# A change to a kernel

A Trainium2 kernel in Tile. Each change is traced through the code before it is run; then its result is given, and at the end why.

## The inputs

From the reference program:

~~~python
D_MODEL = 1024
BATCH = 1
SEQ = 1024
DEPTH = 1
DEC_BATCH = 1
DEC_SEQ = 1024
PAST_LEN = 128
N_META = 16
GRID_W = 64
HEAD_DIM = 64
N_Q_HEADS = 8
N_KV_HEADS = 2
ATTN_WIDTH = N_Q_HEADS * HEAD_DIM
KV_WIDTH = N_KV_HEADS * HEAD_DIM
LRU_WIDTH = D_MODEL - ATTN_WIDTH
LRU_BLOCKS = 8
LRU_BLOCK_W = LRU_WIDTH // LRU_BLOCKS
IN_WIDTH = ATTN_WIDTH + 2 * KV_WIDTH + 2 * LRU_WIDTH
CONV_W = 4
CONV_LEFT = 2
LRU_C = 8.0
ROPE_AXIS_DIM = HEAD_DIM // 2
ROPE_THETA = 10000.0
Q_BLOCK = 128
FFN_HIDDEN = -(-8 * D_MODEL // (3 * 256)) * 256
EPS = 1e-6
kernel_name = "hymba_griffin_axial_gqa_encoder"
_drawn_inputs = setup_inputs
def setup_inputs(seed: int = 0) -> dict:
    key = jax.random.key(seed)
    ks = jax.random.split(key, 24)
    f32 = jnp.float32
    nrm = lambda k, shape, scale: scale * jax.random.normal(k, shape, f32)
    gain = lambda k, shape: 1.0 + 0.02 * jax.random.normal(k, shape, f32)
    u = jax.random.uniform(ks[14], (DEPTH, 2, LRU_WIDTH), f32, minval=0.9, maxval=0.999)
    s = u ** (1.0 / LRU_C)
    lru_lam = jnp.log(s) - jnp.log1p(-s)
    return {
        "x_prompt": jax.random.normal(ks[0], (BATCH, SEQ, D_MODEL), f32),
        "x_sample": jax.random.normal(ks[1], (DEC_BATCH, DEC_SEQ, D_MODEL), f32),
        "meta_tokens": nrm(ks[2], (N_META, D_MODEL), 1.0),
        "norm_mix_g": gain(ks[3], (DEPTH, D_MODEL)),
        "w_in": nrm(ks[4], (DEPTH, D_MODEL, IN_WIDTH), D_MODEL ** -0.5),
        "q_norm_g": gain(ks[5], (DEPTH, HEAD_DIM)),
        "k_norm_g": gain(ks[6], (DEPTH, HEAD_DIM)),
        "conv_w": nrm(ks[7], (DEPTH, CONV_W, LRU_WIDTH), CONV_W ** -0.5),
        "conv_b": nrm(ks[8], (DEPTH, LRU_WIDTH), 0.01),
        "lru_w_a": nrm(ks[9], (DEPTH, 2, LRU_BLOCKS, LRU_BLOCK_W, LRU_BLOCK_W), LRU_BLOCK_W ** -0.5),
        "lru_b_a": nrm(ks[10], (DEPTH, 2, LRU_WIDTH), 0.01),
        "lru_w_x": nrm(ks[11], (DEPTH, 2, LRU_BLOCKS, LRU_BLOCK_W, LRU_BLOCK_W), LRU_BLOCK_W ** -0.5),
        "lru_b_x": nrm(ks[12], (DEPTH, 2, LRU_WIDTH), 0.01),
        "lru_lam": lru_lam,
        "attn_out_g": gain(ks[15], (DEPTH, ATTN_WIDTH)),
        "lru_out_g": gain(ks[16], (DEPTH, LRU_WIDTH)),
        "w_out": nrm(ks[17], (DEPTH, D_MODEL, D_MODEL), D_MODEL ** -0.5),
        "norm_ffn_g": gain(ks[18], (DEPTH, D_MODEL)),
        "w_gate_up": nrm(ks[19], (DEPTH, D_MODEL, 2 * FFN_HIDDEN), D_MODEL ** -0.5),
        "w_down": nrm(ks[20], (DEPTH, FFN_HIDDEN, D_MODEL), FFN_HIDDEN ** -0.5),
        "final_norm_g": gain(ks[21], (D_MODEL,)),
    }
def setup_inputs(seed=0):
    import zlib
    import numpy as np
    out = dict(_drawn_inputs(seed))
    spreads = {}
    factors = {'q_norm_g': 4.66,
     'k_norm_g': 4.675,
     'lru_b_a': 21.95,
     'lru_b_x': 8.0,
     'attn_out_g': 14.993,
     'lru_out_g': 15.025,
     'norm_ffn_g': 5.18,
     'final_norm_g': 7.489}
    for name, (base, spread) in spreads.items():
        noise = np.random.default_rng([zlib.crc32(name.encode()), seed]).standard_normal(out[name].shape)
        drawn = base * np.exp(spread * noise) if base else spread * noise
        out[name] = __import__('jax').numpy.asarray(drawn.astype(out[name].dtype))
    for name, factor in factors.items():
        out[name] = (out[name] * factor).astype(out[name].dtype)
    return out
~~~

## The kernel

This version passes the check below. Parts that the changes do not touch are left out, as marked.

~~~python
from contextlib import ExitStack
import concourse.bass as bass
import concourse.tile as tile
from concourse import mybir
from concourse._compat import with_exitstack
from concourse.masks import make_identity
F32 = mybir.dt.float32
F32R = mybir.dt.float32r
AF = mybir.ActivationFunctionType
ALU = mybir.AluOpType
AX = mybir.AxisListType
PSUM = bass.MemoryType.PSUM
P = 128
D = 1024
KD = D // P
NT = 1024
TT = NT // P
NM = 16
L = NT + NM
HD = 64
NH = 8
NKV = 2
LW = 512
CT = LW // P
# ... lines 25 to 32 left out
def hymba_kernel(ctx, tc, ins, outs, dbg=None):
    nc = tc.nc
    pe, act, dve, pool, sync = nc.tensor, nc.scalar, nc.vector, nc.gpsimd, nc.sync
    sb = ctx.enter_context(tc.tile_pool(name="sb", bufs=1))
    ctx.enter_context(tc.manual_schedule())
    def slot(tag, shape, dt=F32, name=None):
        return sb.tile(shape, dt, tag=tag, name=name or tag)
    def fv(ap):
        return ap.bitcast(F32)
    def dump(name, ap):
        if dbg is not None and name in dbg:
            sync.dma_start(out=dbg[name], in_=ap)
    idf = sb.tile([P, P], F32, name="idf")
    make_identity(nc, idf)
    ones2 = sb.tile([P, 2], F32, name="ones2")
    dve.memset(ones2, 1.0)
    onec = ones2[:, 0:1]
# ... lines 50 to 57 stand in the diff
    convb = sb.tile([P, CT], F32, name="convb")
    hb_a = sb.tile([P, 2, CT], F32, name="hb_a")
    hb_x = sb.tile([P, 2, CT], F32, name="hb_x")
    c2 = sb.tile([P, 2, CT], F32, name="c2")
    c2n = sb.tile([P, 2, CT], F32, name="c2n")
    c2d = sb.tile([P, 2, CT], F32, name="c2d")
    g_att = sb.tile([P, CT], F32, name="g_att")
    g_lru = sb.tile([P, CT], F32, name="g_lru")
    kmeta = sb.tile([NM, P], F32, name="kmeta")
# ... lines 67 to 86 stand in the diff
                for b in range(2):
                    c0 = a * 32 + b * 16
                    dve.tensor_tensor(
                        ropeS[nm][:, :, c0:c0 + 16],
                        rs[:, :, c0:c0 + 16],
# ... lines 92 to 110 stand in the diff
        dve.tensor_scalar(t, e, 2.0, None, ALU.add)
        dve.reciprocal(t, t)
        dve.tensor_tensor(t, t, e, ALU.mult)
        dve.tensor_tensor(t2, t, t, ALU.mult)
        dve.memset(acc, 1.0 / 19.0)
# ... lines 116 to 121 stand in the diff
        dve.tensor_scalar(c2, acc, -0.5 * LRU_C, None, ALU.mult)
        dve.tensor_scalar(c2n, acc, 0.5 * LRU_C, None, ALU.mult)
        dve.tensor_scalar(c2d, acc, -1.0 * LRU_C, None, ALU.mult)
    def rstd(src_ss, n, width, cols=1):
        ms = sm.tile([P, cols], F32, tag=f"ms{cols}", name="ms")
        pool.tensor_scalar(ms[:n], src_ss, 1.0 / width, EPS, ALU.mult, ALU.add)
        r = sm.tile([P, cols], F32, tag=f"rs{cols}", name="rs")
        pool.tensor_tensor(r[:n], ms[:n], negh[:n, :cols], ALU.pow)
        return r
    class WStream:
# ... lines 132 to 138 left out
        def load(self):
# ... lines 140 to 144 left out
            for dst, src in self.items[i]:
                sync.dma_start(out=raw[:, :, dst], in_=src)
            self.raw[i] = raw
        def split(self):
# ... lines 149 to 153 left out
            hi = slot(f"wh{i % 2}", [P, 4, 256], F32R, name="whi")
            lo = slot(f"wl{i % 2}", [P, 4, 256], F32R, name="wlo")
            act.copy(hi, raw)
            self.lo_eng(i).tensor_tensor(lo, raw, fv(hi), ALU.subtract)
            self.out[i] = (hi, lo)
        def prime(self, n_split=1):
            self.load()
            self.load()
            for _ in range(n_split):
                self.split()
        def take(self, i, ahead=True):
            if ahead:
                while self.n_split < min(i + 2, len(self.items)):
# ... lines 167 to 169 left out
    def wcols(w, kh, c0, n):
        return w[kh * 512:(kh + 1) * 512, c0:c0 + n].rearrange("(k p) c -> p k c", p=P)
    def mm3(out, lh, ll, rh, rl, first, last):
        pe.matmul(out, lhsT=lh, rhs=rh, start=first, stop=False)
        pe.matmul(out, lhsT=lh, rhs=rl, start=False, stop=False)
        pe.matmul(out, lhsT=ll, rhs=rh, start=False, stop=last)
        clock[0] += 3 * max(0.107, out.shape[-1] * 0.000422)
    clock = [0.0]
    tasks = []
    def pe_work(us):
        clock[0] += us
    def spawn(g, wait=0.0, front=False):
        tasks.insert(0 if front else len(tasks), [clock[0] + wait, g])
        return g
    def tick(us=0.0):
        clock[0] += us
        for e in list(tasks):
            if e[0] <= clock[0] + 1e-6:
                try:
                    e[0] = clock[0] + (next(e[1]) or 0.2)
                except StopIteration:
                    tasks.remove(e)
    def live(*gs):
        return any(e[1] is g for e in tasks for g in gs)
    def finish(*gs):
        while live(*gs):
            clock[0] = max(clock[0], min(e[0] for e in tasks))
            tick()
    def drain():
        finish(*[e[1] for e in tasks])
        if tasks:
# ... lines 201 to 204 left out
    S_Q = [f"s{i}" for i in range(4)]
    S_Z = [f"s{i}" for i in range(4, 8)]
    S_K, S_C, S_CH, S_CL, S_XIN, S_GW, S_GR = (f"s{i}" for i in range(10, 17))
    X4 = ["XH0", "XH1", "XL0", "XL1"]
    w_in = ins["w_in"][0]
    w_out = ins["w_out"][0]
    def norm_task(src, dst, g_b, n):
        ss = sm.tile([P, 1], F32, tag="ss", name="ss")
        act.activation(dst[:n], src[:n], AF.Square, accum_out=ss[:n])
        r = rstd(ss[:n], n, D)
        yield 1.5
        dve.scalar_tensor_tensor(dst[:n], src[:n], r[:n], g_b[:n], ALU.mult, ALU.mult)
    def trans_half(ps, tag, xn, xs, c0, n, hf):
        tp = ps.tile([P, 4, P], F32, tag=tag, name="tp")
        for i in range(4):
            k = hf * 4 + i
            pe.transpose(tp[:, i, :n], xn[:n, k * P:(k + 1) * P], idf[:n, :n])
            clock[0] += 0.109
        hi, lo = xs[hf][:, :, c0:c0 + n], xs[2 + hf][:, :, c0:c0 + n]
        act.copy(hi, tp[:, :, :n])
        dve.tensor_tensor(lo, tp[:, :, :n], fv(hi), ALU.subtract)
    class Trunk:
        pass
    def p1_begin(T, b):
        T.x = ins["x"][b]
        items = []
        for kh in range(2):
            items.append([(slice(0, 256), wcols(w_in, kh, 512, 256))])
        for ct in range(CT):
            for kh in range(2):
                items.append([
                    (slice(0, 128), wcols(w_in, kh, 768 + ct * P, P)),
                    (slice(128, 256), wcols(w_in, kh, 1280 + ct * P, P)),
                ])
        for qc in range(2):
            for kh in range(2):
                items.append([(slice(0, 256), wcols(w_in, kh, qc * 256, 256))])
        T.ws = WStream(items, lambda i: pool if 2 <= i < 10 else dve)
        T.xs = [slot(t, [P, 4, L], F32R, name="xs" + t) for t in X4]
# ... lines 244 to 257 stand in the diff
            while live(nx):
                yield
            if t + 1 < TT:
                nx = spawn(xnorm(T, t + 1))
            for hf in range(2):
                trans_half(ps, tag, T.xn[t], T.xs, NM + t * P, P, hf)
                yield gap
# ... lines 265 to 271 stand in the diff
        def xk(k):
# ... lines 273 to 293 stand in the diff
                C[:, :, None, :].to_broadcast([P, nt, H, HD]), ALU.mult)
            for t in range(nt):
                sl = slice(t * H * HD, (t + 1) * H * HD)
                xv = xnn[:, sl].rearrange("p (h a b c) -> p h a b c", a=2, b=2, c=16)
                sv = sq[:, sl].rearrange("p (h a b c) -> p h a b c", a=2, b=2, c=16)
                Sv = S[:, t].rearrange("p (a b c) -> p a b c", a=2, b=2)
                for bb in range(2):
# ... lines 301 to 314 stand in the diff
                kk = hf * 4 + k
                xh, xl = xk(kk)
                mm3(kp, xh[:, c0:c0 + n], xl[:, c0:c0 + n], wh[:, k, :], wl[:, k, :], kk == 0, kk == KD - 1)
        def kv_meta_post(kp):
            vs = kp[:, 128:256].rearrange("p (v d) -> p v d", v=NKV)
            act.copy(vmeta[:, :, 0:HD], vs)
            dve.tensor_tensor(vmeta[:, :, HD:P], vs, fv(vmeta[:, :, 0:HD]), ALU.subtract)
            tmp = slot(S_Z[2], [P, 512], name="ropem")
            act.copy(tmp[:NM, 256:384], kp[:, 0:128])
            act.activation(tmp[:NM, 0:128], tmp[:NM, 256:384], AF.Square)
            ss = sm.tile([P, NKV], F32, tag="ssh2", name="ssh")
            dve.tensor_reduce(ss[:NM], tmp[:NM, 0:128].rearrange("p (h d) -> p h d", d=HD), AX.X, ALU.add)
            r = rstd(ss[:NM], NM, HD, NKV)
            yield 2.0
            for v in range(NKV):
                dve.scalar_tensor_tensor(
# ... lines 331 to 369 stand in the diff
        gwr = slot(S_GR, [P, 4, P], name="gwr")
        pool.memset(gwr, 0.0)
        xin = slot(S_XIN, [P, L + 4], name="xin")
        pool.memset(xin[:, 0:2], 0.0)
        pool.memset(xin[:, L + 2:L + 3], 0.0)
        cs = slot(S_C, [P, L], name="c")
        ch = slot(S_CH, [P, L], F32R, name="ch")
        cl = slot(S_CL, [P, L], F32R, name="cl")
        gwt = slot(S_GW, [P, 2, 4, P], F32R, name="gwt")
        cnt = [0]
        def gw_load(ct):
            for e in range(2):
                for i, nm in enumerate(("lru_w_a", "lru_w_x")):
                    sync.dma_start(
                        out=gwr[e * 64:(e + 1) * 64, 2 * i:2 * i + 2, e * 64:(e + 1) * 64],
                        in_=ins[nm][0, :, 2 * ct + e].rearrange("d i j -> i d j"))
        def gate_task(ct, d, c0, c1):
            n = c1 - c0
            o = c0 if d == 0 else NT + c0
            if n == NM:
                tr = arena[:, 8192 - NM:]
# ... lines 391 to 394 left out
            for i, (dst, hb) in enumerate(((tr, hb_a), (v, hb_x))):
                gp = ps_t.tile([P, 512], F32, tag="t", name="gp")
                m = 2 * i + d
                mm3(gp[:, :n], gwt[:, 0, m, :], gwt[:, 1, m, :], ch[:, c0:c1], cl[:, c0:c1], True, True)
                act.activation(dst, gp[:, :n], AF.Tanh, scale=0.5, bias=hb[:, d, ct:ct + 1])
# ... lines 400 to 403 left out
            dve.scalar_tensor_tensor(v, v, 1.0, cs[:, c0:c1], ALU.add, ALU.mult)
            yield 2.4
            dve.scalar_tensor_tensor(w_, w_, 1.0, tr, ALU.add, ALU.mult)
        def conv_task(ct):
            act.copy(gwt[:, 0], gwr)
            pool.tensor_tensor(gwt[:, 1], gwr, fv(gwt[:, 0]), ALU.subtract)
            if ct + 1 < CT:
                gw_load(ct + 1)
            dve.tensor_scalar(cs, xin[:, 0:L], convw[:, ct, 0:1], convb[:, ct:ct + 1], ALU.mult, ALU.add)
            dve.scalar_tensor_tensor(cs, xin[:, 1:1 + L], convw[:, ct, 1:2], cs, ALU.mult, ALU.add)
            yield 1.5
            dve.scalar_tensor_tensor(cs, xin[:, 2:2 + L], convw[:, ct, 2:3], cs, ALU.mult, ALU.add)
            dve.scalar_tensor_tensor(cs, xin[:, 3:3 + L], convw[:, ct, 3:4], cs, ALU.mult, ALU.add)
# ... lines 417 to 419 left out
        def lru_task(ct):
            while ct and live(*live_g[ct - 1]):
                yield
            live_c[ct] = spawn(conv_task(ct))
            yield
            while live(live_c[ct]):
                yield
            act.copy(ch, cs)
# ... lines 428 to 430 left out
            for i, (d, c0, c1) in enumerate([(0, 0, NM), (0, NM, NM + 512), (0, NM + 512, L),
                                             (1, NM + 512, L), (1, NM, NM + 512)]):
                if ct and i == 0:
                    while live(live_f[ct - 1]):
                        yield
                if ct and i == 3:
                    while live(live_r[ct - 1]):
                        yield
                while i > 2 and live(live_g[ct][i - 2]):
                    yield
                live_g[ct].append(spawn(gate_task(ct, d, c0, c1)))
                if i:
                    yield 2.4
            while live(*live_g[ct]):
# ... lines 445 to 449 left out
            rec = sm.tile([P, NT], F32, tag="rope", name="rec", bufs=1)
            def fwd():
                dve.tensor_tensor(lv[:, sf], lv[:, sf], lw[:, sf], ALU.mult)
                dve.tensor_tensor_scan(lv[:, 0:NM], la[:, 0:NM], lv[:, 0:NM], 0.0, ALU.mult, ALU.add)
                yield 1.2
                dve.tensor_tensor_scan(rec, la[:, NM:L], lv[:, NM:L], lv[:, NM - 1:NM], ALU.mult, ALU.add)
            def rev():
# ... lines 457 to 459 left out
                dve.tensor_tensor_scan(lv[:, sr][:, ::-1], la[:, sr][:, ::-1], lv[:, sr][:, ::-1], 0.0,
                                       ALU.mult, ALU.add)
                yield 2.4
                pool.tensor_tensor(rec, rec, lv[:, sr], ALU.add)
            live_f[ct] = spawn(fwd())
            live_r[ct] = spawn(rev())
            yield
            while live(live_f[ct], live_r[ct], *live_z[ct]):
# ... lines 468 to 470 left out
        def gelu_task(ct, o, r0):
            t = z[ct][:, r0:r0 + 512]
            act.activation(t, o, AF.Square)
            dve.tensor_scalar(t, t, GELU_A, 1.0, ALU.mult, ALU.add)
            dve.tensor_tensor(t, o, t, ALU.mult)
            yield 1.8
            act.activation(t, t, AF.Tanh, scale=GELU_S)
# ... lines 478 to 486 stand in the diff
                for ai, (o, w0, c0, c1) in enumerate(accs):
                    for k in range(4):
                        kk = kh * 4 + k
                        xh, xl = xk(kk)
                        mm3(o, wh[:, k, w0:w0 + P], wl[:, k, w0:w0 + P], xh[:, c0:c1], xl[:, c0:c1],
                            kk == 0, kk == KD - 1)
                        if k == 1:
                            tick()
                    if kh == 1:
                        if ct:
                            conv_done(ct - 1)
                        if w0 == 0:
                            act.copy(xin[:, 2 + c0:2 + c1], o)
                            if ai == 0:
                                if b == 0:
                                    pool.tensor_copy(meta_lru[:, ct, :], xin[:, 2:2 + NM])
# ... lines 503 to 542 stand in the diff
        zsum = []
        def z_tasks():
            zw.extend(slot(t, [P, CT, NT], F32R, name="zw") for t in ("XH0", "XL0"))
            zs = slot(S_CH, [P, NT], name="zs")
            zq = slot(S_CL, [P, NT], name="zq")
            zsum.append(zs)
            for ct in range(CT):
                while live(lru_tasks[ct]):
                    yield
                act.mul(zw[0][:, ct], z[ct], g_lru[:, ct:ct + 1])
                dve.scalar_tensor_tensor(zw[1][:, ct], z[ct], g_lru[:, ct:ct + 1], fv(zw[0][:, ct]),
                                         ALU.mult, ALU.subtract)
                act.activation(zs if ct == 0 else zq, z[ct], AF.Square)
                if ct:
# ... lines 557 to 562 stand in the diff
            lru_tasks.append(spawn(lru_task(ct), 1.0))
        q_mm(0, 10)
        q_mm(1, 12)
        raws = []
        for ct in range(2):
            raw = slot(f"wr{ct % 2}", [P, D], name="woraw")
            sync.dma_start(out=raw, in_=w_out[LW + ct * P:LW + (ct + 1) * P, :])
            raws.append(raw)
        drain()
        dump(f"z{b}", z[0])
        wo = [slot(t, [P, CT, D], F32R, name="wL") for t in ("XH1", "XL1")]
        for ct in range(CT):
            act.copy(wo[0][:, ct], raws[ct])
            dve.tensor_tensor(wo[1][:, ct], raws[ct], fv(wo[0][:, ct]), ALU.subtract)
            if ct + 2 < CT:
                raw = slot(f"wr{ct % 2}", [P, D], name="woraw")
                sync.dma_start(out=raw, in_=w_out[LW + (ct + 2) * P:LW + (ct + 3) * P, :])
                raws.append(raw)
        h = slot("H", [P, TT, D], name="h")
        T.h = h
        for t in range(TT):
            sync.dma_start(out=h[:, t, :], in_=T.x[t * P:(t + 1) * P, :])
        st.close()
        T.zw, T.wo, T.zs = zw, wo, zsum[0]
    def attention(T, b):
        h, ktok, vst, qtok = T.h, T.ktok, T.vst, T.qtok
        st = ExitStack()
        ps_s = st.enter_context(tc.tile_pool(name="ps_s", bufs=1, space=PSUM))
        ps_t = st.enter_context(tc.tile_pool(name="ps_t2", bufs=2, space=PSUM))
        ps_v = st.enter_context(tc.tile_pool(name="ps_v", bufs=1, space=PSUM))
        ps_c = st.enter_context(tc.tile_pool(name="ps_c", bufs=1, space=PSUM))
        ps_d = st.enter_context(tc.tile_pool(name="ps_d2", bufs=1, space=PSUM))
        S = ps_s.tile([P, 3, 512], F32, name="S")
        dve.memset(S[:, 2, 346:348], NEG)
        kh_ = [slot(S_Z[v], [P, L], F32R, name=f"kh{v}") for v in range(NKV)]
        kl_ = [slot(S_Z[2 + v], [P, L], F32R, name=f"kl{v}") for v in range(NKV)]
        def k_prep():
            for c0 in (0, 512, 1024):
                n = min(512, L - c0)
                tp = ps_c.tile([P, 512], F32, tag="c", name="ktp")
                if n == 512:
                    for i in range(4):
                        pe.transpose(tp[:, i * P:(i + 1) * P], ktok[:, c0 // P + i, :], idf)
                else:
                    pe.transpose(tp[:, :NM], kmeta, idf[:NM, :NM])
                for v in range(NKV):
                    src = tp[v * HD:(v + 1) * HD, :n]
                    same = slice(v * HD, (v + 1) * HD)
                    other = slice((1 - v) * HD, (2 - v) * HD)
                    act.copy(kh_[v][same, c0:c0 + n], src)
                    act.copy(kh_[v][other, c0:c0 + n], src)
                    dve.tensor_tensor(kl_[v][same, c0:c0 + n], src, fv(kh_[v][same, c0:c0 + n]), ALU.subtract)
                    act.copy(kl_[v][other, c0:c0 + n], fv(kl_[v][same, c0:c0 + n]))
                    yield
        sp = ps_c.tile([P, TT, 2], F32, tag="c", name="sp")
        for t in range(TT):
            pe.matmul(sp[:, t, :], lhsT=T.zs[:, t * P:(t + 1) * P], rhs=ones2, start=True, stop=True)
        ssl = sm.tile([P, TT], F32, tag="ssl", name="ssl")
        dve.tensor_copy(ssl, sp[:, :, 0])
        rl = rstd(ssl, P, LW, TT)
        def out_block(ps, tag, aw, wt, t, hf, r, tmp=None, skip=-1):
            op = ps.tile([P, 512], F32, tag=tag, name="op")
            cs_ = slice(hf * 512, hf * 512 + 512)
            for ct in range(CT):
                a_h, a_l = aw(ct)
                mm3(op, a_h, a_l, wt[0][:, ct, cs_], wt[1][:, ct, cs_], ct == 0, ct == CT - 1)
                if ct < CT - 1 and ct != skip:
                    yield
            if tmp is None:
                dve.scalar_tensor_tensor(h[:, t, cs_], op, r, h[:, t, cs_], ALU.mult, ALU.add)
            else:
                act.mul(tmp[:, hf], op, r)
                pool.tensor_tensor(h[:, t, cs_], tmp[:, hf], h[:, t, cs_], ALU.add)
            yield
        def out_l(ps, tag, t):
            for hf in range(2):
                yield from out_block(ps, tag, lambda ct: (T.zw[0][:, ct, t * P:(t + 1) * P],
                                                          T.zw[1][:, ct, t * P:(t + 1) * P]),
                                     T.wo, t, hf, rl[:, t:t + 1])
        spawn(k_prep())
        for t in range(TT - 1):
            for i, _ in enumerate(out_l(ps_t, "t", t)):
# ... lines 645 to 690 left out
        def expo(j):
            nm = nm_t.pop(j)[:, 3:4]
# ... lines 693 to 721 left out
        def pv(hd):
# ... lines 723 to 737 left out
            dst = at_t[qb][keep, hh // 2, :]
# ... lines 739 to 765 left out
        T.n_x2 = 0
# ... lines 767 to 781 left out
        for j in range(-1, NSUB + 4):
# ... lines 783 to 801 left out
            next(filler, None)
# ... lines 803 to 808 left out
            tick(3.5)
            if j >= 4 and j % 2 == 0 and ((j - 4) // 2) % NH == NH - 1:
                filler = out_a((j - 4) // 2 // NH)
            if j == NSUB:
                T.g2 = sm.tile([P, D], F32, tag="rope", name="gffn", bufs=1)
                sync.dma_start(out=T.g2, in_=bcast_rows(ins["norm_ffn_g"][0]))
                spawn(x2norm(range(6)), 3.0)
        for _ in pvs:
            pass
        next(filler)
        T.ffn_begin()
        xs = T.x2s = [slot(t, [P, 4, NT], F32R, name="x2" + t) for t in ("XH0", None, "XL0", None) if t]
        early = []
        for _ in filler:
            tick()
            while len(early) < min(T.n_x2, 4):
                t = len(early)
                trans_half(ps_t, "t", x2[t], [xs[0], None, xs[1]], t * P, P, 0)
                early.append(t)
        spawn(x2norm(range(6, 8)))
        T.n_early = len(early)
        dump(f"h1{b}", h)
        st.close()
    def ffn(T, b, nxt):
        h = T.h
        out = outs[b]
        st = ExitStack()
        ps_g = st.enter_context(tc.tile_pool(name="ps_g", bufs=5, space=PSUM))
        ps_d = st.enter_context(tc.tile_pool(name="ps_d3", bufs=3, space=PSUM))
        ws = T.ws2
        xs = [T.x2s[0], slot("XH1", [P, 4, NT], F32R, name="x2XH1"), T.x2s[1], slot("XL1", [P, 4, NT], F32R, name="x2XL1")]
        def x2t(hf, ts):
            for t in ts:
                while T.n_x2 <= t:
                    clock[0] = max(clock[0], min(e[0] for e in tasks))
                    tick()
                trans_half(ps_d, "d", T.x2[t], xs, t * P, P, hf)
# ... lines 846 to 848 left out
        def wd_load(t):
            raw = slot((S_CH, S_CL)[t % 2], [P, D], name="wdraw")
            sync.dma_start(out=raw, in_=ins["w_down"][0, t * P:(t + 1) * P, :])
            if t % 3 == 1:
                both = slot("V", [P, 2, D], F32R, name="wdv")
                hi, lo = both[:, 0], both[:, 1]
            else:
                a_, b_ = ("s6", "s7") if t % 3 == 0 else (S_K, S_C)
                hi = slot(a_, [P, D], F32R, name="wdh")
                lo = slot(b_, [P, D], F32R, name="wdl")
            act.copy(hi, raw)
            pool.tensor_tensor(lo, raw, fv(hi), ALU.subtract)
            wd_t[t] = (hi, lo)
        def gu(t, side=iter(())):
            accs = [ps_g.tile([P, 512], F32, tag="g", name="gu") for _ in range(4)]
            ah = slot(f"s{2 * (t % 3)}", [P, NT], F32R, name="acth")
            al = slot(f"s{2 * (t % 3) + 1}", [P, NT], F32R, name="actl")
            for kh in range(2):
                wh, wl = ws.take(2 * t + kh)
                for i in range(4):
                    w0 = (i % 2) * P
                    c0 = (i // 2) * 512
                    for k in range(4):
                        kk = kh * 4 + k
                        mm3(accs[i], wh[:, k, w0:w0 + P], wl[:, k, w0:w0 + P],
                            xs[kh][:, k, c0:c0 + 512], xs[2 + kh][:, k, c0:c0 + 512], kk == 0, kk == KD - 1)
                        if k % 2:
                            next(side, None)
                    if kh == 1 and i % 2 == 1:
                        g, u = accs[i - 1], accs[i]
                        sg = slot(S_XIN if i == 1 else S_GW, [P, 2, 512], name="silu")
                        act.activation(sg[:, 0], g, AF.Tanh, scale=0.5)
                        dve.scalar_tensor_tensor(sg[:, 1], sg[:, 0], 1.0, g, ALU.add, ALU.mult)
                        dve.scalar_tensor_tensor(sg[:, 0], sg[:, 1], 0.5, u, ALU.mult, ALU.mult)
# ... lines 883 to 889 stand in the diff
                    cs_ = slice(hf * 512, hf * 512 + 512)
                    for i, ht in enumerate(ts):
                        ah, al = act_t[ht]
# ... lines 893 to 899 stand in the diff
            for hf in range(2):
                jk = ps_g.tile([P, 512], F32, tag="g", name="jk")
                act.activation(jk, h[:, t, hf * 512:hf * 512 + 512], AF.Square, accum_out=ss[:, hf:hf + 1])
            pool.tensor_tensor(ss[:, 0:1], ss[:, 0:1], ss[:, 1:2], ALU.add)
            r = rstd(ss[:, 0:1], P, D)
            yield 2.5
            dve.scalar_tensor_tensor(h[:, t, :], h[:, t, :], r, gf_b, ALU.mult, ALU.mult)
            sync.dma_start(out=out[t * P:(t + 1) * P, :], in_=h[:, t, :])
        for _ in x2t(0, range(T.n_early, 4)):
            pass
        side = chain(x2t(0, range(4, 8)), x2t(1, range(8)))
        for _ in range(2):
            next(side)
        gu(0, side)
        assert next(side, None) is None
# ... lines 915 to 917 left out
        gf_b = slot(S_GR, [P, D], name="gfin")
        sync.dma_start(out=gf_b, in_=bcast_rows(ins["final_norm_g"]))
        groups = [[t, t + 1] for t in range(0, NHT - 4, 2)] + [[NHT - 4], [NHT - 3, NHT - 2, NHT - 1]]
        nxt_gu = 2
        for i, g in enumerate(groups):
            while nxt_gu <= min(NHT - 1, g[-1] + 1):
# ... lines 924 to 926 left out
            if i + 1 < len(groups):
                for _ in down(g):
                    pass
        assert nxt_gu == NHT
        if nxt is not None:
            p1_begin(nxt, b + 1)
            sync.dma_start(out=nxt.g, in_=bcast_rows(ins["norm_mix_g"][0]))
            xload(nxt, 0)
            xload(nxt, 1)
# ... lines 936 to 938 left out
            spawn(xprep(nxt, ps_g, "g", 0.8))
        for t, hf in down(groups[-1]):
            tick()
            if hf == 1:
                spawn(final(t))
        drain()
        st.close()
    def ffn_stream(T):
        wgu = ins["w_gate_up"][0]
        items = []
        for t in range(NHT):
            for kh in range(2):
                items.append([
                    (slice(0, 128), wcols(wgu, kh, t * P, P)),
                    (slice(128, 256), wcols(wgu, kh, HID + t * P, P)),
                ])
        T.ws2 = WStream(items, lambda i: pool if i % 2 else dve)
        T.ws2.load()
        T.ws2.load()
        T.ws2.split()
    trunks = [Trunk(), Trunk()]
    for T in trunks:
        T.ffn_begin = lambda T=T: ffn_stream(T)
# ... lines 962 to 972 stand in the diff
    T.ws.load()
    for b in range(2):
        p1(trunks[b], b)
        attention(trunks[b], b)
        ffn(trunks[b], b, trunks[1] if b == 0 else None)
_INS = ['meta_tokens', 'norm_mix_g', 'w_in', 'q_norm_g', 'k_norm_g', 'conv_w', 'conv_b',
        'lru_w_a', 'lru_b_a', 'lru_w_x', 'lru_b_x', 'lru_lam', 'attn_out_g', 'lru_out_g', 'w_out',
        'norm_ffn_g', 'w_gate_up', 'w_down', 'final_norm_g']
def rope_tables():
    import numpy as np
    freqs = 10000.0 ** (-np.arange(0, 32, 2, dtype=np.float64) / 32.0)
    t = np.arange(NT)
# ... lines 985 to 989 left out
def build(inputs, dbg_shapes=None):
# ... lines 991 to 993 left out
    arrays, ins = {}, {}
# ... lines 995 to 998 left out
    xs = [put("in_x_prompt", inputs["x_prompt"]), put("in_x_sample", inputs["x_sample"])]
    ins["x"] = [a[0] for a in xs]
    for n in _INS:
        ins[n] = put("in_" + n, inputs[n])
    ins["rope"] = put("in_rope", rope_tables())
    outs = [nc.dram_tensor(f"out_{i}", (1, NT, D), F32, kind="ExternalOutput").ap()[0] for i in range(2)]
    dbg = {n: nc.dram_tensor(n, s, F32, kind="ExternalOutput").ap() for n, s in (dbg_shapes or {}).items()}
    with tile.TileContext(nc) as tc:
        hymba_kernel(tc, ins, outs, dbg)
# ... lines 1008 to 1013 left out
~~~

## The check

Each version is built for the chip and then run in the instruction-level simulator with its race detector on. The run must end, and the outputs must be finite and agree with the reference within bounds. A version can fail by a data race, a semaphore race, a deadlock, NaN or inf, wrong values, a read of memory that it has not written, or a refusal by the build. The simulator fills memory that was never written with NaN and refuses most reads of bytes that still belong to an earlier tile. Tile gives a tile its slot at its first write; tiles of one tag take their slots in the order in which the code first writes them, while other ready work may be reordered; a deadlock over slots is found when the kernel is built.

## Change 1, to the kernel above

~~~diff
--- before.py
+++ after.py
@@ -50,8 +50,8 @@
     negh = sb.tile([P, TT], F32, name="negh")
     dve.memset(negh, -0.5)
     sm = ctx.enter_context(tc.tile_pool(name="sm", bufs=4))
-    ropeC = {}
-    ropeS = {}
+    ropeC = {n: sb.tile([P, TT, HD], F32, name="ropeC" + n) for n in "qk"}
+    ropeS = {n: sb.tile([P, TT, HD], F32, name="ropeS" + n) for n in "qk"}
     gk_b = sb.tile([P, HD], F32, name="gk_b")
     meta_lru = sb.tile([P, CT, NM], F32, name="meta_lru")
     convw = sb.tile([P, CT, 4], F32, name="convw")
@@ -67,20 +67,20 @@
     vmeta = sb.tile([NM, NKV, P], F32R, name="vmeta")
     def bcast_rows(ap, n=P):
         return ap[None, :].to_broadcast([n, ap.shape[0]])
-    def setup_consts():
-        arena = slot("H", [P, 8192], name="setup")
+    def setup_rope():
+        arena = slot(S_Z[3], [P, 1024], name="setup")
+        arena2 = slot(S_Z[2], [P, 1024], name="setup2")
         gq_b = arena[:, 0:HD]
         act.dma_start(out=gq_b, in_=bcast_rows(ins["q_norm_g"][0]))
         act.dma_start(out=gk_b, in_=bcast_rows(ins["k_norm_g"][0]))
-        rc = arena[:, 512:1024].rearrange("p (t d) -> p t d", d=HD)
-        rs = arena[:, 1024:1536].rearrange("p (t d) -> p t d", d=HD)
+        rc = arena2[:, 0:512].rearrange("p (t d) -> p t d", d=HD)
+        rs = arena2[:, 512:1024].rearrange("p (t d) -> p t d", d=HD)
         act.dma_start(out=rc, in_=ins["rope"][0].rearrange("(t p) d -> p t d", p=P))
         act.dma_start(out=rs, in_=ins["rope"][1].rearrange("(t p) d -> p t d", p=P))
+        yield 5.0
         for nm, g, scale in (("q", gq_b, 0.125), ("k", gk_b, 1.0)):
             gs = arena[:, 128:192] if nm == "q" else arena[:, 192:256]
             dve.tensor_scalar(gs, g, scale, None, ALU.mult)
-            ropeC[nm] = sb.tile([P, TT, HD], F32, name="ropeC" + nm)
-            ropeS[nm] = sb.tile([P, TT, HD], F32, name="ropeS" + nm)
             dve.tensor_tensor(ropeC[nm], rc, gs[:, None, :].to_broadcast([P, TT, HD]), ALU.mult)
             gv = gs.rearrange("p (a b c) -> p a b c", a=2, b=2)
             for a in range(2):
@@ -92,19 +92,22 @@
                         gv[:, a, 1 - b, :][:, None, :].to_broadcast([P, TT, 16]),
                         ALU.mult,
                     )
+    def setup_lru():
+        arena = slot(S_GR, [P, 512], name="setup3")
         with nc.allow_non_contiguous_dma(reason="small per-channel parameters"):
             for j in range(4):
                 act.dma_start(out=convw[:, :, j], in_=ins["conv_w"][0, j].rearrange("(c p) -> p c", p=P))
             act.dma_start(out=convb, in_=ins["conv_b"][0].rearrange("(c p) -> p c", p=P))
             act.dma_start(out=g_att, in_=ins["attn_out_g"][0].rearrange("(c p) -> p c", p=P))
             act.dma_start(out=g_lru, in_=ins["lru_out_g"][0].rearrange("(c p) -> p c", p=P))
-            lam = arena[:, 2048:2056].rearrange("p (d c) -> p d c", d=2)
+            lam = arena[:, 256:264].rearrange("p (d c) -> p d c", d=2)
             for dst, nm in ((hb_a, "lru_b_a"), (hb_x, "lru_b_x"), (lam, "lru_lam")):
                 for d in range(2):
                     act.dma_start(out=dst[:, d, :], in_=ins[nm][0, d].rearrange("(c p) -> p c", p=P))
+        yield 14.0
         dve.tensor_scalar(hb_a, hb_a, 0.5, None, ALU.mult)
         dve.tensor_scalar(hb_x, hb_x, 0.5, None, ALU.mult)
-        w = lambda i: arena[:, 2056 + 8 * i:2064 + 8 * i].rearrange("p (d c) -> p d c", d=2)
+        w = lambda i: arena[:, 264 + 8 * i:272 + 8 * i].rearrange("p (d c) -> p d c", d=2)
         ab, e, t, t2, acc, mx = (w(i) for i in range(6))
         dve.scalar_tensor_tensor(ab, lam, -1.0, lam, ALU.mult, ALU.max)
         act.activation(e, ab, AF.Exp, scale=-1.0)
@@ -116,6 +119,7 @@
         for k in range(8, -1, -1):
             dve.tensor_tensor(acc, acc, t2, ALU.mult)
             dve.tensor_scalar(acc, acc, 1.0 / (2 * k + 1), None, ALU.add)
+            yield 0.6
         dve.tensor_tensor(acc, acc, t, ALU.mult)
         dve.tensor_scalar(mx, lam, -1.0, 0.0, ALU.mult, ALU.max)
         dve.scalar_tensor_tensor(acc, acc, 2.0, mx, ALU.mult, ALU.add)
@@ -244,14 +248,17 @@
         T.g = sm.tile([P, D], F32, tag="rope", name="gmix", bufs=1)
         T.xt = {}
         T.xn = {}
+        T.xt_tags = [S_CH, S_CL] + (S_Q[0:2] if b == 0 else [])
+        T.xn_tags = [S_XIN, S_GW] + (S_Q[2:4] if b == 0 else [])
+        T.nbuf = len(T.xt_tags)
     def xload(T, t):
-        T.xt[t] = slot((S_CH, S_CL)[t % 2], [P, D], name="xt")
+        T.xt[t] = slot(T.xt_tags[t % T.nbuf], [P, D], name="xt")
         sync.dma_start(out=T.xt[t], in_=T.x[t * P:(t + 1) * P, :])
     def xnorm(T, t):
-        T.xn[t] = slot((S_XIN, S_GW)[t % 2], [P, D], name="xn")
+        T.xn[t] = slot(T.xn_tags[t % T.nbuf], [P, D], name="xn")
         yield from norm_task(T.xt.pop(t), T.xn[t], T.g, P)
-        if t + 2 < TT:
-            xload(T, t + 2)
+        if t + T.nbuf < TT:
+            xload(T, t + T.nbuf)
     def xprep(T, ps, tag, gap):
         nx = spawn(xnorm(T, 0))
         for t in range(TT):
@@ -265,7 +272,7 @@
             T.ready = t + 1
     def p1(T, b):
         st = ExitStack()
-        ps_a = st.enter_context(tc.tile_pool(name="ps_a", bufs=1, space=PSUM))
+        ps_a = st.enter_context(tc.tile_pool(name="ps_a", bufs=3, space=PSUM))
         ps_t = st.enter_context(tc.tile_pool(name="ps_t", bufs=3, space=PSUM))
         ps_d = st.enter_context(tc.tile_pool(name="ps_d", bufs=2, space=PSUM))
         ws, xs = T.ws, T.xs
@@ -273,21 +280,26 @@
             return xs[k // 4][:, k % 4], xs[2 + k // 4][:, k % 4]
         ktok = slot(S_K, [P, TT, P], name="ktok")
         vst = slot("V", [P, TT, NKV, P], F32R, name="vst")
-        qtok = [slot(S_Q[i], [P, 2, 512], name=f"qtok{i}") for i in range(4)]
-        T.ktok, T.vst, T.qtok = ktok, vst, qtok
-        def norm_rope(ps, dst, C, S, nt, H, tmp):
+        qtok = T.qtok = []
+        T.ktok, T.vst = ktok, vst
+        def norm_rope(ps, dst, C, S, nt, H, tags, prev, done):
             n = nt * H * HD
+            act.activation(dst, ps, AF.Square)
+            ss = sm.tile([P, nt * H], F32, tag=f"ssh{nt * H}", name="ssh")
+            dve.tensor_reduce(ss.rearrange("p (t h) -> p t h", t=nt), dst.rearrange("p t (h d) -> p t h d", d=HD),
+                              AX.X, ALU.add)
+            r = rstd(ss, P, HD, nt * H)
+            yield 2.0 + 0.17 * nt * H
+            while live(*prev):
+                yield
+            tmp = slot(tags, [P, D], name="ropet")
             xnn, sq = tmp[:, 0:n], tmp[:, 512:512 + n]
-            act.activation(sq.rearrange("p (t d) -> p t d", t=nt), ps, AF.Square)
-            ss = sm.tile([P, nt * H], F32, tag=f"ssh{nt * H}", name="ssh")
-            dve.tensor_reduce(ss, sq.rearrange("p (h d) -> p h d", d=HD), AX.X, ALU.add)
-            r = rstd(ss, P, HD, nt * H)
-            yield 1.5 + 0.17 * nt * H
             for t in range(nt):
                 dve.tensor_tensor(
                     xnn[:, t * H * HD:(t + 1) * H * HD].rearrange("p (h d) -> p h d", d=HD),
                     ps[:, t, :].rearrange("p (h d) -> p h d", d=HD),
                     r[:, t * H:(t + 1) * H][:, :, None].to_broadcast([P, H, HD]), ALU.mult)
+            done.append(1)
             yield 0.4 * nt
             pool.tensor_tensor(
                 dst.rearrange("p t (h d) -> p t h d", d=HD), xnn.rearrange("p (t h d) -> p t h d", t=nt, d=HD),
@@ -301,14 +313,15 @@
                     pool.tensor_tensor(
                         sv[:, :, :, bb, :], xv[:, :, :, 1 - bb, :],
                         Sv[:, :, bb, :][:, None].to_broadcast([P, H, 2, 16]), ALU.mult)
-            pool.tensor_tensor(dst, dst, sq.rearrange("p (t d) -> p t d", t=nt), ALU.add)
+            yield 3.0 * n / 512
+            dve.tensor_tensor(dst, dst, sq.rearrange("p (t d) -> p t d", t=nt), ALU.add)
+        k_tasks, q_tasks, q_done = [], [], {}
         def kv_post(t, kp):
             vs = kp[:, 128:256].rearrange("p (v d) -> p v d", v=NKV)
             act.copy(vst[:, t, :, 0:HD], vs)
             dve.tensor_tensor(vst[:, t, :, HD:P], vs, fv(vst[:, t, :, 0:HD]), ALU.subtract)
             yield from norm_rope(kp[:, None, 0:128], ktok[:, t:t + 1, :], ropeC["k"][:, t:t + 1, :],
-                                 ropeS["k"][:, t:t + 1, :], 1, NKV,
-                                 slot(S_Z[t % 2], [P, D], name="ropek"))
+                                 ropeS["k"][:, t:t + 1, :], 1, NKV, S_Z[0], k_tasks[t - 1:t] if t else [], [])
         def kv_half(kp, c0, n, w, hf):
             wh, wl = w[hf]
             for k in range(4):
@@ -331,39 +344,47 @@
                     kmeta[:, v * HD:(v + 1) * HD], tmp[:NM, 256 + v * HD:256 + (v + 1) * HD],
                     r[:NM, v:v + 1], gk_b[:NM], ALU.mult, ALU.mult)
         w = [ws.take(0, False), ws.take(1, False)]
-        T.ready = 0 if b == 0 else TT
         def xm_task():
             xm = slot(S_C, [P, D], name="xm")
-            xmn = slot(S_GR, [P, D], name="xmn")
+            xmn = slot(S_Z[1], [P, D], name="xmn")
             sync.dma_start(out=xm[:NM], in_=ins["meta_tokens"])
             yield 3.0
             yield from norm_task(xm, xmn, T.g, NM)
             yield 1.5
             for hf in range(2):
                 trans_half(ps_t, "t", xmn, xs, 0, NM, hf)
-        xm = None
         if b == 0:
-            xp = spawn(xprep(T, ps_t, "t", 1.3))
-        for t in range(TT):
-            while T.ready <= t:
-                clock[0] = max(clock[0], min(e[0] for e in tasks))
-                tick()
-            if b == 0 and t == TT - 3:
-                xm = spawn(xm_task())
+            n0, n1 = xnorm(T, 0), xnorm(T, 1)
+            for g in (n0, n1, n0, n1):
+                next(g, None)
+            xm = spawn(xm_task(), 12.0)
+            rp, lr = spawn(setup_rope()), spawn(setup_lru())
+        for t in range(TT + 1):
+            if b == 0 and t + 2 < TT:
+                nx = spawn(xnorm(T, t + 2))
             kp = ps_d.tile([P, 256], F32, tag="d", name="kvp")
             for hf in range(2):
-                kv_half(kp, NM + t * P, P, w, hf)
+                if b == 0 and t < TT:
+                    trans_half(ps_t, "t", T.xn[t], xs, NM + t * P, P, hf)
                 tick()
-            spawn(kv_post(t, kp))
+                if t:
+                    kv_half(kp, NM + (t - 1) * P, P, w, hf)
+                tick()
+            if t:
+                if b == 0:
+                    finish(rp)
+                k_tasks.append(spawn(kv_post(t - 1, kp)))
+            if b == 0 and t < TT:
+                finish(nx)
         if b == 0:
-            finish(xm)
+            finish(xm, lr)
             kp = ps_d.tile([NM, 256], F32, tag="d", name="kvm")
             for hf in range(2):
                 kv_half(kp, 0, NM, w, hf)
                 tick()
-            spawn(kv_meta_post(kp))
+            k_tasks.append(spawn(kv_meta_post(kp)))
         arena = slot("H", [P, 8192], name="arena")
-        z = [slot(S_Z[ct], [P, NT], name=f"z{ct}") for ct in range(CT)]
+        z = {}
         NB_ = L + NT
         la, lv, lw = (arena[:, i * NB_:(i + 1) * NB_] for i in range(3))
         ltr = [arena[:, 3 * NB_ + 512 * i:3 * NB_ + 512 * (i + 1)] for i in range(2)]
@@ -478,9 +499,9 @@
             dve.scalar_tensor_tensor(t, t, 1.0, o, ALU.add, ALU.mult)
         lin_chunks = [(0, 348), (348, 694), (694, L)] if b == 0 else [(NM, NM + 512), (NM + 512, L)]
         def lru_mm(ct, wbase):
-            pin = ps_a.tile([P, 3, 512], F32, tag="a", name="pin")
+            pin = [ps_a.tile([P, 512], F32, tag="a", name="pin") for _ in lin_chunks]
             pg = [ps_d.tile([P, 512], F32, tag="d", name="pg") for _ in range(2)]
-            accs = [(pin[:, i, :c1 - c0], 0, c0, c1) for i, (c0, c1) in enumerate(lin_chunks)]
+            accs = [(pin[i][:, :c1 - c0], 0, c0, c1) for i, (c0, c1) in enumerate(lin_chunks)]
             accs += [(pg[i], 128, NM + 512 * i, NM + 512 * (i + 1)) for i in range(2)]
             for kh in range(2):
                 wh, wl = ws.take(wbase + kh)
@@ -503,40 +524,42 @@
                                 else:
                                     pool.tensor_copy(xin[:, 2:2 + NM], meta_lru[:, ct, :])
                         else:
+                            if ct not in z:
+                                finish(*k_tasks)
+                                z[ct] = slot(S_Z[ct], [P, NT], name=f"z{ct}")
                             live_z.setdefault(ct, []).append(spawn(gelu_task(ct, o, c0 - NM)))
                     tick()
-        q_tasks = []
         def conv_done(ct):
             while ct not in live_c:
                 clock[0] = max(clock[0], min(e[0] for e in tasks))
                 tick()
             finish(live_c[ct])
         def q_mm(qc, wbase):
-            finish(*q_tasks)
-            pin = ps_a.tile([P, 3, 2, 256], F32, tag="a", name="qp")
-            pd = ps_d.tile([P, 2, 256], F32, tag="d", name="qp2")
-            banks = [pin[:, i] for i in range(3)] + [pd]
+            banks = []
             for kh in range(2):
                 wh, wl = ws.take(wbase + kh)
                 for t in range(TT):
+                    i = t // 2
+                    if kh == 0 and t % 2 == 0:
+                        while qc and not q_done[i]:
+                            clock[0] = max(clock[0], min(e[0] for e in tasks))
+                            tick()
+                        ps = ps_a if i < 3 else ps_d
+                        banks.append(ps.tile([P, 2, 256], F32, tag="a" if i < 3 else "d", name="qp"))
                     c0 = NM + t * P
                     for k in range(4):
                         kk = kh * 4 + k
                         xh, xl = xk(kk)
-                        mm3(banks[t // 2][:, t % 2, :], xh[:, c0:c0 + P], xl[:, c0:c0 + P], wh[:, k, :], wl[:, k, :],
+                        mm3(banks[i][:, t % 2, :], xh[:, c0:c0 + P], xl[:, c0:c0 + P], wh[:, k, :], wl[:, k, :],
                             kk == 0 and t % 2 == 0, kk == KD - 1 and t % 2 == 1)
-                    if t % 2 == 0:
-                        tick()
-                    if t % 2 == 1:
-                        if kh == 1:
-                            i = t // 2
-                            conv_done(CT - 1)
-                            if qc * 4 + i >= 2:
-                                finish(q_tasks[qc * 4 + i - 2])
-                            tmp = slot((S_XIN, S_GR)[i % 2], [P, D], name="ropeq")
-                            q_tasks.append(spawn(norm_rope(banks[i], qtok[i][:, :, qc * 256:(qc + 1) * 256],
-                                            ropeC["q"][:, t - 1:t + 1, :], ropeS["q"][:, t - 1:t + 1, :], 2, 4, tmp)))
-                        tick()
+                    if t % 2 == 1 and kh == 1:
+                        conv_done(CT - 1)
+                        q_done[qc * 4 + i] = []
+                        q_tasks.append(spawn(norm_rope(
+                            banks[i], qtok[i][:, :, qc * 256:(qc + 1) * 256], ropeC["q"][:, t - 1:t + 1, :],
+                            ropeS["q"][:, t - 1:t + 1, :], 2, 4, (S_XIN, S_GR)[i % 2],
+                            q_tasks[-2:-1], q_done[qc * 4 + i])))
+                    tick()
                 if qc == 1 and kh == 0:
                     spawn(z_tasks())
         zw = []
@@ -557,6 +580,7 @@
                     pool.tensor_tensor(zs, zs, zq, ALU.add)
                 yield
         lru_tasks = []
+        qtok.extend(slot(S_Q[i], [P, 2, 512], name=f"qtok{i}") for i in range(4))
         gw_load(0)
         for ct in range(CT):
             lru_mm(ct, 2 + 2 * ct)
@@ -883,7 +907,7 @@
                         act.copy(ah[:, c0:c0 + 512], sg[:, 0])
                         dve.tensor_tensor(al[:, c0:c0 + 512], sg[:, 0], fv(ah[:, c0:c0 + 512]), ALU.subtract)
             act_t[t] = (ah, al)
-        def down(ts):
+        def down(ts, tmps=None):
             for t in range(TT):
                 for hf in range(2):
                     op = ps_d.tile([P, 512], F32, tag="d", name="dn")
@@ -893,7 +917,12 @@
                         wh, wl = wd_t[ht]
                         mm3(op, ah[:, t * P:(t + 1) * P], al[:, t * P:(t + 1) * P], wh[:, cs_], wl[:, cs_],
                             i == 0, i == len(ts) - 1)
-                    dve.tensor_tensor(h[:, t, cs_], op, h[:, t, cs_], ALU.add)
+                    if tmps is None or hf == 0:
+                        dve.tensor_tensor(h[:, t, cs_], op, h[:, t, cs_], ALU.add)
+                    else:
+                        tmp = tmps[:, t % 2]
+                        act.copy(tmp, op)
+                        pool.tensor_tensor(h[:, t, cs_], tmp, h[:, t, cs_], ALU.add)
                     yield t, hf
         def final(t):
             ss = sm.tile([P, 2], F32, tag="ssf", name="ssf")
@@ -962,11 +991,12 @@
     T = trunks[0]
     p1_begin(T, 0)
     xload(T, 0)
+    sync.dma_start(out=T.g, in_=bcast_rows(ins["norm_mix_g"][0]))
     T.ws.load()
     xload(T, 1)
     T.ws.load()
-    act.dma_start(out=T.g, in_=bcast_rows(ins["norm_mix_g"][0]))
-    setup_consts()
+    xload(T, 2)
+    xload(T, 3)
     T.ws.split()
     T.ws.split()
     T.ws.load()
~~~

### Trace

1. Hunks in order.
- `ropeC`/`ropeS` tiles are created up front with the same shapes.
- `setup_rope` becomes a task on tags s7 and s6 ([P,1024]), with `yield 5.0`.
- `setup_lru` becomes a task on `S_GR` ([P,512]), offsets 256 to 312.
- Yields are added in the series loop.
- `xt`/`xn` rings hold 4 tags for b=0 (adding s0,s1 and s2,s3) and 2 for b=1.
- `ps_a` goes to bufs=3.
- `norm_rope` squares into `dst`, takes `tmp` late after `prev`, appends to `done`.
- The final add moves to DVE; k `tmp` is s4 only.
- The kv loop is skewed to 9 trips; `xmn` moves to s5; `z` becomes lazy.
- `pin` becomes single-bank tiles.
- `z[ct]` is made after `finish(*k_tasks)`; `q_mm` makes banks one by one.
- `qtok` is created later.
- `down` gains `tmps` (two hunks); both printed calls leave it None.
- `T.g` loads on sync; `xload` 2 and 3 are added; `setup_consts()` goes.

2. Bounds and space. `rc`, `rs` fill `arena2` 0:1024; `w(5)` ends at 312, under 512. Each new SBUF tile is at most 4 KiB, on a tag that already held 4 KiB. PSUM: `ps_a` 3, `ps_t` 3, `ps_d` 2, so 8 banks.

3. Setup readers. `finish(rp)` precedes every `kv_post` spawn, so `ropeC`, `ropeS`, `gk_b` are written first. `finish(xm, lr)` precedes the meta matmul, `gwr` on `S_GR` and "ropem" on s6. The `allow_non_contiguous_dma` block closes before `yield 14.0`.

4. x rings, b=0. `for g in (n0, n1, n0, n1)` completes norms 0 and 1 and issues `xload` 4 and 5 on `S_CH`, `S_CL` after their readers. Trip t spawns `xnorm(t+2)` on tag (t+2)%4, whose last tile `xn[t-2]` was transposed in trip t-2. `finish(nx)` ends each trip, so `xn[t+2]` is complete. Loads 6 and 7 follow norms 2 and 3 on s0, s1. At t=6,7 `nx` is already dead. `qtok` takes s0..s3 first in `q_mm`. For b=1 `nbuf` is 2, and `drain()` in `ffn` finishes `xprep`.

5. Trip 0 calls `ps_d.tile(...)` and never writes it. A slot is given at first write, so this `kp` holds neither bank.

6. Does `kp` get reused before its last reader is issued? Tag "d" has 2 slots; the last read is the `xnn` multiply. Costs: `trans_half` 0.436, `kv_half` 1.296. With b=0 the ticks fall at c+0.44, 1.73, 2.17, 3.47. K0 is spawned at 5.44. Trip 2: the Square runs at c+0.44, wakes at c+2.78, and the multiply is issued at c+3.47. Trip 3's matmul reuses that bank afterwards. In trip 3 K0 runs its Pool part at the first tick and its add at the second, so it is dead before K1 tests `live(*prev)`.

7. Trip 8 of b=0 and trips 1 to 8 of b=1 have ticks at c, c+1.30, c+1.30, c+2.59. The older task does its Pool part at c+1.30 and wakes at c+2.05. It is removed at c+2.59, earlier in the list than the newer task, which woke at c+2.34 and issues its multiply in the same tick. The bank is free for the next trip, and s4 passes from task to task in order.

8. Tail. b=0: "kvm" needs K6's bank, read at the end of trip 8. K7's multiply is issued at c+4.36, in the first `pin` chunk; `kv_meta_post` reads its bank at c+3.48; `pg[0]` is first written at ai=3. b=1: K7's multiply comes at c+3.9, `pg[0]` starts at c+5.2. `z[0]` on s4 waits for `finish(*k_tasks)`, which includes the meta task holding s6; `xmn` on s5 ended earlier. Each slot's readers precede the next first write.

9. New operands. `act.activation(dst, ps, AF.Square)` has [P,1,128] or [P,2,256] on both sides, PSUM to SBUF. The reduce maps [P,t,h,64] to [P,t,h], the index `t*H+h` that `r[:, t * H:(t + 1) * H]` reads. The Pool multiply then overwrites all of `dst` from `xnn`; Tile orders it after the reduce on that tile. `sq` is fully written by bb=0 and bb=1 before the DVE add, whose two SBUF inputs both start at partition 0. No Pool instruction touches `ps`.

10. `q_mm`. `q_tasks[-2:-1]` is evaluated before the append: empty for tasks 0 and 1, task 0 for task 2, task 2 for task 4. That is the previous owner of the same tag, `S_XIN` or `S_GR`, and stands in for the removed `finish`. `conv_done(CT - 1)` precedes each spawn, so `xin` and `gwr` have no readers left. For qc=1, `while qc and not q_done[i]` holds bank i until task i has issued its PSUM multiply; this replaces `finish(*q_tasks)`. For qc=0 the `pin` tiles were read inline by `act.copy`.

11. Tag "rs8" has 4 slots. A qc=1 task is spawned in kh=1, after all four `q_done` of qc=0 were met in kh=0, so at most 4 `r` tiles are live.

12. Accumulation flags. The Trainium skill, "PSUM — Partial Sum Buffer", states that a start flag clears the written-bits of the whole bank, and that groups on disjoint columns may share one start. Each `qp` tile is one bank with `kk == 0 and t % 2 == 0` as its only start; the odd t overwrites its own 256 columns first. Each `pin` is a bank with one group.

13. Does `zs` on `S_CH` arrive while `ch` is still needed by the gates of ct=3? Dropping `finish(*q_tasks)` brings `z_tasks` earlier. It is spawned after three kh passes of 8×1.296, at least 31 after `lru_mm(3)`, with a tick every 1.3. The printed yields of ct=3 are 1.0 to start, 1.5 in the conv and 2.4 between gate spawns, about 12 to the last spawn, plus waits on ct=2, which had a further 21 of head start. Lines 400 to 403 and 417 to 419, which may hold more yields, are left out. The printed figures leave a wide margin.

14. Weighing. No fault follows from the printed lines. The riskiest new access is the reuse of the two "d" banks under the skewed loop, closed by the tick order of steps 6 to 8; the q banks are closed by `while qc and not q_done[i]`. A slot deadlock at step 13 is possible only through unseen yields. The version should pass.

Verdict before the run: it passes the check (chance of passing: 77 in 100).

### Result

The version passed the check.

## Why change 1 passed

A near version deadlocked:

~~~text
DeadlockException: Deadlock detected!
Tile ropet_809 (needed by I-810, InstTensorTensor from kernel.py::298) is waiting for a slot of tag 's4' of pool 'sb' (bufs=1); all of that tag's slots are held by ropem_794.
Tile wraw_869 (needed by I-870, InstDMACopy from kernel.py::150) is waiting for a slot of tag 'wr0' of pool 'sb' (bufs=1); all of that tag's slots are held by wraw_776.
Tile whi_865 (needed by I-867, InstTensorCopy from kernel.py::160) is waiting for a slot of tag 'wh0' of pool 'sb' (bufs=1); all of that tag's slots are held by whi_772.
[cut]
~~~

From that version to this one:

~~~diff
--- before.py
+++ after.py
@@ -333,5 +333,5 @@
             act.copy(vmeta[:, :, 0:HD], vs)
             dve.tensor_tensor(vmeta[:, :, HD:P], vs, fv(vmeta[:, :, 0:HD]), ALU.subtract)
-            tmp = slot(S_Z[0], [P, 512], name="ropem")
+            tmp = slot(S_Z[2], [P, 512], name="ropem")
             act.copy(tmp[:NM, 256:384], kp[:, 0:128])
             act.activation(tmp[:NM, 0:128], tmp[:NM, 256:384], AF.Square)
@@ -383,7 +383,7 @@
                 kv_half(kp, 0, NM, w, hf)
                 tick()
-            spawn(kv_meta_post(kp))
+            k_tasks.append(spawn(kv_meta_post(kp)))
         arena = slot("H", [P, 8192], name="arena")
-        z = [slot(S_Z[ct], [P, NT], name=f"z{ct}") for ct in range(CT)]
+        z = {}
         NB_ = L + NT
         la, lv, lw = (arena[:, i * NB_:(i + 1) * NB_] for i in range(3))
@@ -525,4 +525,7 @@
                                     pool.tensor_copy(xin[:, 2:2 + NM], meta_lru[:, ct, :])
                         else:
+                            if ct not in z:
+                                finish(*k_tasks)
+                                z[ct] = slot(S_Z[ct], [P, NT], name=f"z{ct}")
                             live_z.setdefault(ct, []).append(spawn(gelu_task(ct, o, c0 - NM)))
                     tick()
~~~

The tightest place is tag s4, one slot (`bufs=1`). The change puts the scratch tile of every `kv_post` task there and takes it late, `tmp = slot(tags, [P, D], name="ropet")` after the yield. `while live(*prev)` chains only the `kv_post` tasks; `kv_meta_post` has no such wait before its scratch write.

With c the spawn of the last `kv_post` (b=0), that task squares at c+1.30 and wakes at c+3.64. The meta task writes "ropem" at c+3.47 and sleeps 2.0. The "ropet" multiply is traced on DVE at c+4.36, and the last read of "ropem", `dve.scalar_tensor_tensor` into `kmeta`, only at c+6.11.

The near version had "ropem" on `S_Z[0]`. The message shows the rule: `ropet_809` waits for s4, held by `ropem_794`, and a slot frees only after its holder's last access, here its last reader. That reader likely sat behind the blocked multiply, with `tc.manual_schedule()` keeping the traced order; the Trainium skill, "PSUM — Partial Sum Buffer", states that the VectorE queue is strict FIFO. The `wr0` and `wh0` waits likely follow from this stall.

`slot(S_Z[2], [P, 512], name="ropem")` keeps it right. Tag s6 was last held by `arena2`, whose readers `finish(rp)` has already traced, so the two overlapping scratch tiles use different slots.

On a chip. No chip run of this version is shown, and a pass in the simulator leaves that open.

The trace in hindsight. Steps 3 and 8 decided it: they placed "ropem" on s6 and timed the tail, though step 14 ranked the "d" banks as riskiest, not s4.

Step 6, last tick and multiply at "3.47": 2×(0.436+1.2964) is 3.46. Step 8, "c+3.48": 2×1.2964+2×0.4406 is 3.47. Step 13, "about 12 to the last spawn": three 2.4 yields precede it, so the figures named sum to 1.0+1.5+7.2 = 9.7. No ordering changes.

Step 13 rested on left-out lines; the pass settles that no slot deadlock arises on `S_CH`, and that the unwritten `kp` of step 5 builds.

To carry over. When a change moves a scratch tile to another one-slot tag or delays its first write past a yield, list every task that uses that tag. Check in traced order that the holder's last access, read or write, comes before the next tile's first write, above all when both run on one engine.
